# A change to a kernel

A Trainium2 kernel in raw Bass. Each change is traced through the code before it is run; then its result is given, and at the end why.

## The inputs

From the reference program:

~~~python
D_MODEL = 1024
BATCH = 1
SEQ = 256
DEPTH = 2
DEC_BATCH = 8
DEC_SEQ = 1
PAST_LEN = 2048
PAGE_SIZE = 128
POOL_WIDTH = D_MODEL // 2
LRU_WIDTH = D_MODEL - POOL_WIDTH
MIX_WIDTH = POOL_WIDTH + LRU_WIDTH
IN_WIDTH = POOL_WIDTH + 2 * LRU_WIDTH
POOL_WINDOWS = (2, 4, 8, 16)
N_POOL_GROUPS = len(POOL_WINDOWS)
POOL_GROUP_DIM = POOL_WIDTH // N_POOL_GROUPS
POOL_BUF = max(POOL_WINDOWS) - 1
N_LRU_HEADS = 8
LRU_HEAD_DIM = LRU_WIDTH // N_LRU_HEADS
CONV_WIDTH = 4
LRU_C = 8.0
D_FF = 128 * int(round(8 * D_MODEL / 3 / 128))
N_MOD = 9
ALPHA = (2 * DEPTH) ** 0.25
BETA = (8 * DEPTH) ** -0.25
LN_EPS = 1e-5
kernel_name = "hybrid_pool_rglru_macaron_deepnorm_step"
_drawn_inputs = setup_inputs
def setup_inputs(seed: int = 0) -> dict:
    key = jax.random.key(seed)
    ks = jax.random.split(key, 32)
    f32 = jnp.float32
    n = lambda k, s, sc: jax.random.normal(k, s, f32) * sc
    u = jax.random.uniform(ks[20], (DEPTH, LRU_WIDTH), f32, 0.9, 0.999)
    s = u ** (1.0 / LRU_C)
    lam = jnp.log(s) - jnp.log1p(-s)
    return {
        "x_prompt": n(ks[0], (BATCH, SEQ, D_MODEL), 1.0),
        "x_sample": n(ks[1], (DEC_BATCH, DEC_SEQ, D_MODEL), 1.0),
        "state_pool": n(ks[2], (DEPTH, DEC_BATCH, POOL_BUF, POOL_WIDTH), 1.0),
        "state_conv": n(ks[3], (DEPTH, DEC_BATCH, CONV_WIDTH - 1, LRU_WIDTH), 1.0),
        "state_rglru": n(ks[4], (DEPTH, DEC_BATCH, LRU_WIDTH), 0.5),
        "c_prompt": n(ks[5], (BATCH, D_MODEL), 1.0),
        "c_sample": n(ks[6], (DEC_BATCH, D_MODEL), 1.0),
        "w_ada": n(ks[7], (DEPTH, D_MODEL, N_MOD * D_MODEL), 0.1 * D_MODEL ** -0.5),
        "b_ada": n(ks[8], (DEPTH, N_MOD * D_MODEL), 0.01),
        "ffn1_wgu": n(ks[9], (DEPTH, D_MODEL, 2 * D_FF), D_MODEL ** -0.5),
        "ffn1_wdown": n(ks[10], (DEPTH, D_FF, D_MODEL), BETA * D_FF ** -0.5),
        "w_in": n(ks[11], (DEPTH, D_MODEL, IN_WIDTH), D_MODEL ** -0.5),
        "w_out": n(ks[12], (DEPTH, MIX_WIDTH, D_MODEL), BETA * MIX_WIDTH ** -0.5),
        "w_pool": n(ks[13], (DEPTH, N_POOL_GROUPS, POOL_GROUP_DIM, POOL_GROUP_DIM), POOL_GROUP_DIM ** -0.5),
        "pool_scale": 1.0 + n(ks[14], (DEPTH, POOL_WIDTH), 0.1),
        "conv_w": n(ks[15], (DEPTH, CONV_WIDTH, LRU_WIDTH), CONV_WIDTH ** -0.5),
        "conv_b": n(ks[16], (DEPTH, LRU_WIDTH), 0.01),
        "w_rg_a": n(ks[17], (DEPTH, N_LRU_HEADS, LRU_HEAD_DIM, LRU_HEAD_DIM), LRU_HEAD_DIM ** -0.5),
        "b_rg_a": n(ks[18], (DEPTH, LRU_WIDTH), 0.01),
        "w_rg_x": n(ks[19], (DEPTH, N_LRU_HEADS, LRU_HEAD_DIM, LRU_HEAD_DIM), LRU_HEAD_DIM ** -0.5),
        "b_rg_x": n(ks[21], (DEPTH, LRU_WIDTH), 0.01),
        "lru_lambda": lam,
        "ffn2_wgu": n(ks[22], (DEPTH, D_MODEL, 2 * D_FF), D_MODEL ** -0.5),
        "ffn2_wdown": n(ks[23], (DEPTH, D_FF, D_MODEL), BETA * D_FF ** -0.5),
        "ln_g": 1.0 + n(ks[24], (DEPTH, 3, D_MODEL), 0.02),
        "ln_b": n(ks[25], (DEPTH, 3, D_MODEL), 0.02),
    }
def setup_inputs(seed=0):
    import zlib
    import numpy as np
    out = dict(_drawn_inputs(seed))
    spreads = {}
    factors = {'b_rg_a': 26.194, 'b_rg_x': 8.0}
    for name, (base, spread) in spreads.items():
        noise = np.random.default_rng([zlib.crc32(name.encode()), seed]).standard_normal(out[name].shape)
        drawn = base * np.exp(spread * noise) if base else spread * noise
        out[name] = __import__('jax').numpy.asarray(drawn.astype(out[name].dtype))
    for name, factor in factors.items():
        out[name] = (out[name] * factor).astype(out[name].dtype)
    return out
~~~

## The kernel

This version passes the check below. Parts that the changes do not touch are left out, as marked.

~~~python
from contextlib import ExitStack
import concourse.bass as bass
from concourse import mybir
from concourse.alu_op_type import AluOpType as ALU
ACT = mybir.ActivationFunctionType
F32 = mybir.dt.float32
F32R = mybir.dt.float32r
AX_X = mybir.AxisListType.X
P = 128
SLOTS = 3
ADA_SLOTS = 4
WINDOWS = (2, 4, 8, 16)
VECTOR_STEPS = 174
class Own:
    def __init__(self, eng, sem):
        self.eng, self.sem, self.base, self.n = eng, sem, 0, 0
    def did(self, ins):
        ins.then_inc(self.sem, 1)
        self.n += 1
    def wait(self):
        self.eng.wait_ge(self.sem, self.base + self.n)
    def then(self, ins):
        self.did(ins)
        self.wait()
def trunk(nc: bass.Bass, x_prompt, x_sample, state_pool, state_conv, state_rglru, c_prompt, c_sample,
          w_ada, b_ada, ffn1_wgu, ffn1_wdown, w_in, w_out, w_pool, pool_scale, conv_w, conv_b,
          w_rg_a, b_rg_a, w_rg_x, b_rg_x, lru_lambda, ffn2_wgu, ffn2_wdown, ln_g, ln_b,
          y_prompt, y_sample, pool_prompt, conv_prompt, h_prompt, pool_sample, conv_sample, h_sample):
    DEPTH, D, _ = w_in.shape
    TP = x_prompt.shape[1]
    B = x_sample.shape[0]
    T = TP + B
    DT = D // P
    FT = ffn1_wdown.shape[1] // P
    WT = pool_scale.shape[1] // P
    BUF = state_pool.shape[2]
    CW = conv_w.shape[1]
    NMOD = w_ada.shape[2] // D
    HD = w_rg_a.shape[2]
    C = 1 + B
    ALPHA = (2 * DEPTH) ** 0.25
    EPS = 1e-5 / ALPHA ** 2
    LRU_C = 8.0
    assert (TP, DT, FT, WT, CW, HD, BUF) == (256, 8, 21, 4, 4, 64, 15)
    UP_UNITS, DOWN_UNITS, IN_UNITS, OUT_UNITS = FT, 12, 6, 6
    UNITS = 2 * (UP_UNITS + DOWN_UNITS) + IN_UNITS + OUT_UNITS
    UP = (0, UP_UNITS + DOWN_UNITS + IN_UNITS + OUT_UNITS)
    DOWN = (UP[0] + UP_UNITS, UP[1] + UP_UNITS)
    IN = DOWN[0] + DOWN_UNITS
    OUT = IN + IN_UNITS
    ROUNDS = UNITS // SLOTS
    assert UNITS % SLOTS == 0
    OUT_PLAN = [(0, 2, 0), (2, 3, 0), (5, 3, 0), (5, 3, 1), (2, 3, 1), (0, 2, 1)]
    S1, SC1, G1, S2, SC2, G2, S3, SC3, G3 = range(NMOD)
    CHUNKS = 4
    HALVES = 2
    PIECES = 4
    N_PARAM = 17
    with ExitStack() as ctx:
        def sb(name, shape, dt=F32, c=ctx):
            return c.enter_context(nc.sbuf_tensor(name, shape, dt))
        def sem(name):
            return ctx.enter_context(nc.semaphore(name))
# ... lines 64 to 78 left out
            ul = sb("ul", [P, WT, CW - 1 + T], c=c2)
            xc = sb("xc", [P, WT, T], c=c2)
            rg = sb("rg", [P, WT, T], c=c2)
            ig = sb("ig", [P, WT, T], c=c2)
# ... lines 83 to 99 left out
        last_ln = sb("last_ln", [P, 2, DT])
        spare = sb("spare", [P, 1])
        mod = sb("mod", [P, NMOD, DT, C])
# ... lines 103 to 112 left out
        pT = sb("pT", [P, NMOD * DT + 6 * DT])
# ... lines 114 to 118 left out
        small = sb("small", [P, WT, B])
        h0 = sb("h0", [P, WT, B])
        wp = sb("wp", [P, WT, P])
        wg = sb("wg", [P, 2, WT, P])
        bank = [ctx.enter_context(nc.psum_tensor(f"bank{i}", [P, 512], F32)) for i in range(8)]
        ADA_PART = (6, 7)
        ADA_OUT = [(6, 6)] * NMOD
        ADA_OUT[S1], ADA_OUT[SC1] = (3, 3), (6, 5)
        MEAN, VAR = 4, 5
        GATE_BANKS = (4, 5, 0, 1, 2, 3, 0, 1)
        bias_mod = pT[:, 0:NMOD * DT].rearrange("p (v m) -> p v m", v=NMOD)
        ln_gT = pT[:, NMOD * DT:NMOD * DT + 3 * DT].rearrange("p (v m) -> p v m", v=3)
        ln_bT = pT[:, NMOD * DT + 3 * DT:NMOD * DT + 6 * DT].rearrange("p (v m) -> p v m", v=3)
        pscT, cbT, baT, bxT, lamT = (qT[:, WT * i:WT * (i + 1)] for i in (0, 5, 6, 7, 8))
        cwT = qT[:, WT:5 * WT].rearrange("p (k m) -> p k m", k=CW)
        c8, nc8 = sp[:, 0], sp[:, 1]
        x_landed = sem("x_landed")
        c_landed = sem("c_landed")
        param_landed = sem("param_landed")
# ... lines 138 to 157 left out
        half_out = sem("half_out")
        mod_read = sem("mod_read")
# ... lines 160 to 175 left out
        xc_ready = sem("xc_ready")
# ... lines 177 to 198 left out
        vector_steps = sem("vector_steps")
# ... lines 200 to 207 left out
        def _(sync):
            with sync.Fori(0, DEPTH) as l:
                def slot_free(unit):
                    sync.wait_ge(lo_split, l * UNITS + unit + 1)
                def load_unit(unit, slot, halves):
                    slot_free(unit)
                    for dst, src in halves:
                        sync.dma_start(dst, src).then_inc(w_landed[slot], 16)
                def tiles(slot, c):
                    return raw[:, slot].rearrange("p (k c) -> p k c", c=c)
                def load_gate_up(f, tile, unit, slot):
                    half = raw[:, slot].rearrange("p (h k c) -> p h k c", h=2, c=P)
                    load_unit(unit, slot, [(half[:, h], gu_view[f][l, h, tile]) for h in range(2)])
                def load_down(f, pair, third, unit):
                    dst, src = tiles(third, 2 * P), down_view[f][l, third, pair]
                    load_unit(unit, third, [(dst[:, 0:4], src[:, 0:4]), (dst[:, 4:7], src[:, 4:7])])
                def load_ada(v, chunks=range(CHUNKS)):
                    for c in chunks:
                        sync.wait_ge(ada_used, l * (NMOD * CHUNKS) + (v * CHUNKS + c + 1))
                        sync.dma_start(ada_raw[:, c], ada_view[l, v, c // 2, c % 2]).then_inc(ada_landed[c], 16)
                def load_gate_ups(f, first, end=UP_UNITS // SLOTS):
                    with sync.Fori(first, end) as r:
                        for j in range(SLOTS):
                            load_gate_up(f, r * SLOTS + j, r * SLOTS + (UP[f] + j), j)
                def load_downs(f, first=0, end=DOWN_UNITS // SLOTS):
                    with sync.Fori(first, end) as pair:
                        for third in range(3):
                            load_down(f, pair, third, pair * SLOTS + (DOWN[f] + third))
                load_ada(S1)
                load_gate_up(0, 0, 0, 0)
                load_ada(SC1)
                load_gate_up(0, 1, 1, 1)
                load_gate_up(0, 2, 2, 2)
                load_gate_ups(0, 1, 4)
                load_ada(G1)
                load_gate_ups(0, 4)
                load_downs(0, 0, 2)
                load_ada(S2)
                load_downs(0, 2)
                load_ada(SC2)
                for i in range(IN_UNITS):
                    if i == 3:
                        load_ada(G2)
                    dst = tiles(i % SLOTS, 2 * P)
                    load_unit(IN + i, i % SLOTS, [(dst[:, 4 * k:4 * k + 4], in_view[l, i, :, 4 * k:4 * k + 4])
# ... lines 253 to 276 left out
        def _(pool):
# ... lines 278 to 280 left out
            pool.memset(eps[:], EPS).then_inc(consts, 1)
            pool.memset(wg[:], 0.0).then_inc(consts, 1)
            for g, w in enumerate(WINDOWS):
                pool.memset(inv_head[:, g, w - 1:16], 1.0 / w).then_inc(consts, 1)
# ... lines 285 to 294 left out
            with pool.Fori(0, DEPTH) as l:
                def load(dst, src):
                    pool.dma_start(dst, src).then_inc(param_landed, 16)
                lw = lambda a: a[l].rearrange("(r c) -> r c", c=P)
                nb, nl = NMOD * DT, 3 * DT
# ... lines 300 to 335 left out
        def _(pe):
            def transpose_rows(out, rows):
                return pe.transpose(out, rows, ident[0:rows.shape[0], 0:rows.shape[0]])
# ... lines 339 to 353 left out
            def layer(l):
                def unit_ready(unit):
                    pe.wait_ge(lo_split, l * UNITS + unit + (1 + SLOTS))
                def product(out, hi, lo, r_hi, r_lo, start, stop, done=None):
                    pe.matmul(out, hi, r_hi, start=start, stop=False)
                    pe.matmul(out, hi, r_lo, start=False, stop=False)
                    mm = pe.matmul(out, lo, r_hi, start=False, stop=stop)
                    if stop and done is not None:
                        mm.then_inc(done, 1)
                    return mm
                def weight(slot, i):
                    return w_hi[:, slot, i * P:(i + 1) * P], w_lo[:, slot, i * P:(i + 1) * P]
                def ada_part(v, h):
                    if h == 0 and v != SC1:
                        pe.wait_ge(mod_read, l * NMOD + (v + 1))
                    pe.wait_ge(part_ready, l * (NMOD * HALVES) + (v * HALVES + h + 1))
                    for k in range(DT):
                        c = 2 * h + k // 4
                        if k % 4 == 0:
                            pe.wait_ge(ada_landed[c], (l * NMOD + (v + 1)) * 16)
                        for g in range(4):
                            mm = pe.matmul(bank[ADA_PART[h]][32 * g:32 * g + 32, 0:P], cT[:, k, :],
                                           ada_raw[:, c, k % 4, g * P:(g + 1) * P], start=k == 0, stop=k == DT - 1,
                                           tile_position=(0, 32 * g))
                        if k % 4 == 3:
                            mm.then_inc(ada_used, 1)
                def ada_turn(v, h):
                    pe.wait_ge(part_ready, l * (NMOD * HALVES) + (v * HALVES + h + 3))
                    mm = pe.transpose(bank[ADA_OUT[v][h]][:, (h + 1) * P:(h + 2) * P], part[:, h], ident[:])
                    if h:
                        mm.then_inc(mod_out, 1)
                    elif v == SC1:
                        mm.then_inc(half_out, 1)
                def ada_rest(v):
                    ada_part(v, 1)
                    ada_turn(v, 0)
                    ada_turn(v, 1)
                def ada(v):
                    ada_part(v, 0)
                    ada_rest(v)
                def mean(i):
                    pe.wait_ge(sums_ready, l * 3 + (i + 1))
                    pe.matmul(bank[MEAN][:, 0:T], mean_w[:], zsum[:], start=True, stop=True).then_inc(stat_out, 1)
                def variance(i):
                    for m in range(DT):
                        if m % 2 == 0:
                            pe.wait_ge(squared, l * (3 * DT // 2) + (i * DT // 2 + m // 2 + 1))
                        mm = pe.matmul(bank[VAR][:, 0:T], mean_w[:], sq[:, m], start=m == 0, stop=m == DT - 1)
                    mm.then_inc(stat_out, 1)
                def turn_rows():
                    for b, src, a, n in ((2, up, TP, BUF + B), (3, ul, TP, CW - 1 + B), (4, hs, TP - 1, 1 + B)):
                        for m in range(WT):
                            t = pe.transpose(bank[b][0:n, m * P:(m + 1) * P], src[:, m, a:a + n], ident[:])
                        t.then_inc(rows_out, 1)
                def norm_beside(i, v, after):
                    ada_part(v, 0)
                    mean(i)
                    ada_rest(v)
                    variance(i)
                    ada_part(after, 0)
                    if i == 1:
                        turn_rows()
                    ada_part(after, 1)
                def keep_warm(n):
                    for _ in range(n):
                        pe.matmul(bank[ADA_PART[1]][:, 0:P], ident[:], ident[:], start=True, stop=True)
                def inputs_ready(first, k):
                    pe.wait_ge(m_ready, l * (3 * DT + 2) + (first + k + 1))
# ... lines 422 to 437 left out
                def feed_forward(f, vectors):
                    with pe.Fori(0, UP_UNITS // SLOTS) as r:
                        for j in range(SLOTS):
                            if j == 0 and f == 0:
                                pe.wait_ge(prep_read, l * 2 + 2)
                            if j == 1 and f == 1:
                                pe.wait_ge(rows_ready, l * 3 + 3)
                            unit_ready(r * SLOTS + (UP[f] + j))
                            turn = l * (2 * FT) + r * SLOTS + (f * FT + j + 1)
                            pe.wait_ge(gate_read, turn)
                            if j == 0:
                                pe.wait_ge(up_read, turn)
                                for k in range(DT):
                                    inputs_ready(f * (2 * DT + 2), k)
                                    product(bank[2 * j][:, 0:T], *weight(j, k), m_hi[:, k], m_lo[:, k],
                                            k == 0, k == DT - 1, gate_done)
                                    product(bank[2 * j + 1][:, 0:T], *weight(j, DT + k), m_hi[:, k], m_lo[:, k],
                                            k == 0, k == DT - 1, units_done)
                                continue
                            for k in range(DT):
                                product(bank[2 * j][:, 0:T], *weight(j, k), m_hi[:, k], m_lo[:, k],
                                        k == 0, k == DT - 1, gate_done)
                            pe.wait_ge(up_read, turn)
                            for k in range(DT):
                                product(bank[2 * j + 1][:, 0:T], *weight(j, DT + k), m_hi[:, k], m_lo[:, k],
                                        k == 0, k == DT - 1, units_done)
                    if f == 0:
                        ada_part(vectors[0], 0)
                        ada_part(vectors[0], 1)
                    for pair in range(4):
                        down_pair(f, pair, vectors[0])
                        if pair == 1 and len(vectors) > 1:
                            ada(vectors[1])
                ada(S1)
                ada_part(SC1, 0)
                pe.wait_ge(param_landed, (l + 1) * (16 * N_PARAM))
                for m in range(WT):
                    transpose_rows(bank[0][:, m * 120:(m + 1) * 120], s_rows[0:B * BUF, m * P:(m + 1) * P])
                for m in range(WT):
                    transpose_rows(bank[1][:, m * 32:(m + 1) * 32], r_rows[:, m * P:(m + 1) * P])
                transpose_rows(bank[1][:, 128:248], p_rows[0:120, :])
                transpose_rows(bank[1][:, 248:284], q_rows[0:36, :]).then_inc(prep_out, 1)
                ada_turn(SC1, 0)
                ada_part(SC1, 1)
                ada_turn(SC1, 1)
                feed_forward(0, [G1, S2])
                norm_beside(0, SC2, G2)
                def recurrence_gates():
                    pe.wait_ge(xc_ready, l + 1)
                    pe.wait_ge(gates_read, l * 2 + 1)
                    for i, b in enumerate(GATE_BANKS):
                        if i >= 6:
                            pe.wait_ge(sig_done, l * (2 * WT) + i - 3)
                        pe.matmul(bank[b][:, 0:T], wg[:, i // WT, i % WT, :], xc[:, i % WT, :],
                                  start=True, stop=True).then_inc(gate_mm, 1)
                for u in range(IN_UNITS):
                    if u == 1:
                        ada_turn(G2, 0)
                        ada_turn(G2, 1)
                    if u == 5:
                        recurrence_gates()
                        pe.wait_ge(sig_done, l * (2 * WT) + 2)
                    unit_ready(IN + u)
# ... lines 501 to 520 left out
                for i, (m0, n, kh) in enumerate(OUT_PLAN):
# ... lines 522 to 525 left out
                    if i == 2:
                        pe.wait_ge(mod_read, l * NMOD + (S3 + 2))
                    if i % 3 == 0:
                        inputs_ready(2 * DT, kh)
# ... lines 530 to 551 left out
        def _(act):
# ... lines 553 to 558 left out
            def layer(l):
                def split(unit, rounds, slot):
                    act.wait_ge(w_landed[slot], (l * ROUNDS + rounds + 1) * 32)
                    act.wait_ge(units_done, l * UNITS + unit + 1)
                    act.activation(w_hi[:, slot], raw[:, slot], ACT.Copy).then_inc(hi_split, 1)
                def split_at(unit):
                    split(unit, unit // SLOTS, unit % SLOTS)
                def ada_copy(v, halves=(0, 1)):
                    for h in halves:
                        act.wait_ge(ada_used, l * (NMOD * CHUNKS) + (v * CHUNKS + 2 * h + 2 + ADA_SLOTS))
                        act.activation(part[:, h], bank[ADA_PART[h]][:, 0:P], ACT.Copy).then_inc(part_ready, 1)
                def norm(i, v):
                    act.activation(spare[:], eps[:], ACT.Sqrt)
                    if v is not None:
                        ada_copy(v, (0,))
                    for g in range(DT // 2):
                        act.wait_ge(centred, l * (3 * DT // 2) + (i * DT // 2 + g + 1))
                        act.activation(sq[:, 2 * g:2 * g + 2], z[:, 2 * g:2 * g + 2], ACT.Square).then_inc(squared, 1)
                    if v is not None:
                        ada_copy(v, (1,))
                    act.wait_ge(stat_out, l * 6 + (2 * i + 2))
                    act.activation(rstd[:], bank[VAR][:, 0:T], ACT.Sqrt, bias=eps[:]).then_inc(std_ready, 1)
                def modulate(i, piece, m0=0, n=DT):
                    def full(m):
                        act.wait_ge(normed, l * (3 * DT) + (i * DT + m + 1))
                        act.activation(sq[:, m, 0:TP], z[:, m, 0:TP], ACT.Identity, scale=coef[:, 0, m, 0:1],
                                       bias=coef[:, 1, m, 0:1]).then_inc(m_full, 1)
                    def high(m):
                        act.wait_ge(m_full, l * (3 * DT) + (i * DT + m + 1))
                        act.activation(m_hi[:, m], sq[:, m], ACT.Copy).then_inc(m_hi_done, 1)
                    act.wait_ge(coef_ready, l * PIECES + (piece + 1))
                    full(m0)
                    act.wait_ge(sample_full, l * PIECES + (piece + 1))
                    high(m0)
                    full(m0 + 1)
                    for m in range(m0 + 2, m0 + n):
                        full(m)
                        high(m - 1)
                    high(m0 + n - 1)
                def feed_forward(f, vectors):
                    with act.Fori(0, UP_UNITS // SLOTS) as r:
                        for j in range(SLOTS):
                            n = UP[f] + j + 2
                            split(r * SLOTS + n, r + n // SLOTS, n % SLOTS)
                            turn = l * (2 * FT) + r * SLOTS + (f * FT + j + 1)
                            act.wait_ge(gate_done, turn)
                            act.activation(gate_act[:], bank[2 * j][:, 0:T], ACT.Silu).then_inc(gate_read, 1)
                            act.wait_ge(up_read, turn + 3)
                            act.activation(h_hi[:, r * SLOTS + j], h_full[:], ACT.Copy).then_inc(h_hi_done, 1)
                    ada_copy(vectors[0])
                    for i in range(DOWN_UNITS - (2 if f else 0)):
                        split_at(DOWN[f] + i + 2)
                        if i == 1 and f == 0:
                            act.wait_ge(lam_ready, l + 1)
                            act.activation(sp[:, 4], sp[:, 3], ACT.Exp).then_inc(lam_exp, 1)
                        if i == 5 and len(vectors) > 1:
                            ada_copy(vectors[1])
# ... lines 616 to 625 left out
                for i in range(IN_UNITS):
# ... lines 627 to 635 left out
                        o.then_inc(ul_copied, 1)
                    if i >= 4:
                        act.wait_ge(x_ready, l * (3 * DT) + 2 * DT)
                        act.wait_ge(units_done, l * UNITS + IN + i + 1 + SLOTS)
                        for j in range(2):
                            o = act.activation(z[:, WT + 2 * (i - 4) + j], bank[2 * (i % 3) + j][:, 0:T],
                                               ACT.Copy)
                        o.then_inc(gates_read, 1)
                    if i == 4:
                        for n, gb in enumerate(GATE_BANKS):
                            act.wait_ge(gate_mm, l * (2 * WT) + n + 1)
                            dst, b = ((rg, baT), (ig, bxT))[n // WT]
                            m = n % WT
                            act.activation(dst[:, m], bank[gb][:, 0:T], ACT.Sigmoid,
                                           bias=b[:, m:m + 1]).then_inc(sig_done, 1)
                        act.wait_ge(sig_done, (l + 1) * (2 * WT))
                        for m in range(WT):
                            act.activation(tt[:, m], rg[:, m], ACT.Tanh, scale=c8[:, m:m + 1])\
                               .then_inc(decay_done, 1)
                        for m in range(WT):
                            act.activation(av[:, m], rg[:, m], ACT.Exp, scale=nc8[:, m:m + 1])\
                               .then_inc(decay_done, 1)
                for g in range(WT):
# ... lines 659 to 662 left out
                act.activation(m_hi[:, 0:WT], z[:, 0:WT], ACT.Copy).then_inc(m_hi_done, 1)
                split_at(OUT + 1)
                ada_copy(S3, (0,))
                act.wait_ge(ratio_ready, l + 1)
                act.activation(rg[:], tt[:], ACT.Sqrt).then_inc(root_done, 1)
                ada_copy(S3, (1,))
                split_at(OUT + 2)
                act.wait_ge(gates_read, l * 2 + 2)
                act.activation(z[:, WT:], z[:, WT:], ACT.Gelu_apprx_tanh).then_inc(gelu_done, 1)
                act.wait_ge(ylru_done, l + 1)
                act.activation(m_hi[:, WT:], z[:, WT:], ACT.Copy).then_inc(m_hi_done, 1)
                for i in range(1, OUT_UNITS):
                    split_at(OUT + i + 2)
                norm(1, SC3)
                modulate(2, 3)
                feed_forward(1, [G3])
                norm(2, None)
            with act.Fori(0, DEPTH) as l:
                layer(l)
            for m in range(DT):
                act.wait_ge(normed, DEPTH * (3 * DT) + m + 1)
                act.activation(x[:, m], z[:, m], ACT.Identity, scale=ln_gT[:, 2, m:m + 1],
                               bias=ln_bT[:, 2, m:m + 1]).then_inc(final_x, 1)
        @block.vector
        def _(dve):
# ... lines 688 to 699 left out
            def layer(l):
                own.base, own.n = l * VECTOR_STEPS + prologue, 0
                def split(unit, slot):
                    dve.wait_ge(hi_split, l * UNITS + unit + 1)
                    dve.tensor_tensor(w_lo[:, slot], raw[:, slot], w_hi[:, slot].bitcast(F32), ALU.subtract)\
                       .then_inc(lo_split, 1)
                def half_turned(v, h):
                    return bank[ADA_OUT[v][h]][:, (h + 1) * P:(h + 2) * P]\
                        .rearrange("p (m c) -> p m c", c=32)[:, :, 0:C]
                def bias(v, m0, n):
                    return bias_mod[:, v, m0:m0 + n].unsqueeze(2).broadcast_to([P, n, C])
                def finish_vector(v):
                    dve.wait_ge(mod_out, l * NMOD + (v + 1))
                    if v == SC1:
                        dve.tensor_tensor(mod[:, v, 4:8], half_turned(v, 1), bias(v, 4, 4), ALU.add).then_inc(mod_read, 1)
                    else:
                        both = bank[ADA_OUT[v][0]][:, P:3 * P].rearrange("p (m c) -> p m c", c=32)[:, :, 0:C]
                        dve.tensor_tensor(mod[:, v], both, bias(v, 0, DT), ALU.add).then_inc(mod_read, 1)
                    if v in (G1, G2, G3):
                        factor = (1.0 if v == G2 else 0.5) / ALPHA
                        dve.wait_ge(mod_read, l * NMOD + (v + 2))
                        own.did(dve.tensor_scalar(mod[:, v], mod[:, v], factor, factor, ALU.mult, ALU.add))
                def coefficients(shift, scale, g, b, m0=0, n=DT):
                    own.wait()
                    t = slice(m0, m0 + n)
                    g, b = (a[:, t].unsqueeze(2).broadcast_to([P, n, C]) for a in (g, b))
                    own.then(dve.tensor_tensor(coef[:, 1, t], mod[:, scale, t], b, ALU.mult))
                    own.did(dve.tensor_tensor(coef[:, 1, t], coef[:, 1, t], mod[:, shift, t], ALU.add))
                    dve.tensor_tensor(coef[:, 0, t], mod[:, scale, t], g, ALU.mult).then_inc(coef_ready, 1)
                def modulate_samples(piece, m0=0, n=DT):
                    t = slice(m0, m0 + n)
                    dve.wait_ge(coef_ready, l * PIECES + (piece + 1))
                    own.then(dve.tensor_tensor(sq[:, t, TP:T], z[:, t, TP:T], coef[:, 0, t, 1:C], ALU.mult))
                    dve.tensor_tensor(sq[:, t, TP:T], sq[:, t, TP:T], coef[:, 1, t, 1:C], ALU.add)\
                       .then_inc(sample_full, 1)
                def split_input(i, m0=0, n=DT):
                    for m in range(m0, m0 + n):
                        dve.wait_ge(m_hi_done, l * (3 * DT + 2) + (m + 1 + (0, DT, 2 * DT + 2)[i]))
                        dve.tensor_tensor(m_lo[:, m], sq[:, m], m_hi[:, m].bitcast(F32), ALU.subtract)\
                           .then_inc(m_ready, 1)
                def residual(tiles, gate, read, first, last):
                    own.wait()
                    for m, b in tiles:
                        dve.wait_ge(x_ready, l * (3 * DT) + ({G1: 0, G2: DT, G3: 2 * DT}[gate] + m + 1))
                        own.did(dve.scalar_tensor_tensor(z[:, m, 0:TP], bank[b][:, 0:TP], mod[:, gate, m, 0:1],
                                                         x[:, m, 0:TP], ALU.mult, ALU.add))
# ... lines 746 to 760 left out
                def norm(i, shift=None, scale=None, units=()):
                    dve.wait_ge(stat_out, l * 6 + (2 * i + 1))
                    for g in range(DT // 2):
                        a = 2 * g
                        dve.tensor_tensor(z[:, a:a + 2], z[:, a:a + 2],
                                          bank[MEAN][:, 0:T].unsqueeze(1).broadcast_to([P, 2, T]),
                                          ALU.subtract).then_inc(centred, 1)
                    for unit in units:
                        split(unit, unit % SLOTS)
                    if scale is not None:
                        finish_vector(scale)
                        dve.wait_ge(mod_read, l * NMOD + (scale + 2))
                        coefficients(shift, scale, ln_gT[:, i], ln_bT[:, i])
                    dve.wait_ge(centred, (l * 3 + (i + 1)) * (DT // 2))
                    dve.wait_ge(std_ready, l * 3 + (i + 1))
                    own.did(dve.reciprocal(rstd[:], rstd[:]))
                    own.wait()
                    for m in range(DT):
                        o = dve.tensor_tensor(z[:, m, 0:TP], z[:, m, 0:TP], rstd[:, 0:TP], ALU.mult)
                        if m == 0:
                            own.did(o)
                            dve.tensor_tensor(z[:, :, TP:T], z[:, :, TP:T],
                                              rstd[:, TP:T].unsqueeze(1).broadcast_to([P, DT, B]), ALU.mult)\
                               .then_inc(normed, 1)
                            if scale is not None:
                                dve.wait_ge(normed, l * (3 * DT) + ((i + 1) * DT + 1))
                                modulate_samples(i + 2)
                        else:
                            o.then_inc(normed, 1)
                def negative_lambda():
                    own.did(dve.tensor_scalar(sp[:, 2], lamT, -1.0, None, ALU.mult))
                    own.wait()
                    dve.tensor_tensor(sp[:, 3], sp[:, 2], lamT, ALU.min).then_inc(lam_ready, 1)
                    dve.wait_ge(lam_ready, l + 1)
# ... lines 795 to 809 left out
                def feed_forward(f, gate, between):
                    with dve.Fori(0, UP_UNITS // SLOTS) as r:
                        for j in range(SLOTS):
                            n = UP[f] + j + 2
                            split(r * SLOTS + n, n % SLOTS)
                            turn = l * (2 * FT) + r * SLOTS + (f * FT + j + 1)
                            dve.wait_ge(units_done, l * UNITS + r * SLOTS + (UP[f] + j + 1 + SLOTS))
                            dve.wait_ge(gate_read, turn + 3)
                            dve.wait_ge(h_ready, turn)
                            dve.tensor_tensor(h_full[:], gate_act[:], bank[2 * j + 1][:, 0:T], ALU.mult)\
                               .then_inc(up_read, 1)
                            dve.wait_ge(h_hi_done, turn)
                            dve.tensor_tensor(h_lo[:, r * SLOTS + j], h_full[:],
                                              h_hi[:, r * SLOTS + j].bitcast(F32), ALU.subtract)\
                               .then_inc(h_ready, 1)
                    for i in range(DOWN_UNITS):
                        n = DOWN[f] + i + 2
                        if n < UNITS and i < DOWN_UNITS - 1:
                            split(n, n % SLOTS)
                        if i == 0 and f == 0:
                            negative_lambda()
                        if i == 1:
                            finish_vector(between[0])
                        if i == 3 and f == 0:
                            softplus()
                        if i == 5 and len(between) > 1:
                            finish_vector(between[1])
                        if i % 3 == 2:
                            pair = i // 3
                            dve.wait_ge(units_done, l * UNITS + (DOWN[f] + i + 1 + SLOTS))
                            residual([(2 * pair + i, 2 * (pair % 2) + i) for i in range(2)], gate,
                                     (pair_read, l * 8 + (f * 4 + pair + 1 + 2)), 0, DT - 1)
                split(0, 0)
                dve.wait_ge(prep_out, l + 1)
                own.did(dve.tensor_copy(pT[:], bank[1][:, 128:248]))
                own.wait()
                scales = bias_mod[:, SC1::SC2 - SC1]
                own.did(dve.tensor_scalar(scales, scales, 1.0, None, ALU.add))
                own.did(dve.tensor_copy(qT[:], bank[1][:, 248:284]))
                turned = bank[1][:, 0:WT * 32].rearrange("p (m r) -> p m r", r=32)
                for m in range(WT):
                    own.did(dve.tensor_copy(uls[:, m, :, 0:CW - 1],
                                            turned[:, m, 0:B * (CW - 1)].rearrange("p (b t) -> p b t", b=B)))
                dve.tensor_copy(h0[:], turned[:, :, 24:24 + B]).then_inc(prep_read, 1)
                for m in range(WT):
                    o = dve.tensor_copy(us[:, m, :, 0:BUF],
                                        bank[0][:, m * B * BUF:(m + 1) * B * BUF].rearrange("p (b t) -> p b t", b=B))
                    if m < WT - 1:
                        own.did(o)
                    else:
                        o.then_inc(prep_read, 1)
                dve.wait_ge(prep_read, (l + 1) * 2)
                finish_vector(S1)
                dve.wait_ge(half_out, l + 1)
                own.did(dve.tensor_tensor(mod[:, SC1, 0:4], half_turned(SC1, 0), bias(SC1, 0, 4), ALU.add))
                dve.wait_ge(mod_read, l * NMOD + (S1 + 2))
                coefficients(S1, SC1, last_ln[:, 0], last_ln[:, 1], 0, 4)
                modulate_samples(0, 0, 4)
                split_input(0, 0, 4)
                finish_vector(SC1)
                dve.wait_ge(mod_read, l * NMOD + (SC1 + 2))
                coefficients(S1, SC1, last_ln[:, 0], last_ln[:, 1], 4, 4)
                modulate_samples(1, 4, 4)
                split_input(0, 4, 4)
                dve.wait_ge(x_ready, l * (3 * DT) + DT)
                own.did(dve.tensor_copy(last_ln[:, 0], ln_gT[:, 2]))
                own.did(dve.tensor_copy(last_ln[:, 1], ln_bT[:, 2]))
# ... lines 877 to 880 left out
                own.did(dve.memset(up[:, :, 0:BUF], 0.0))
                own.did(dve.memset(ul[:, :, 0:CW - 1], 0.0))
                def convolve(tiles):
                    for m in tiles:
                        own.did(dve.tensor_scalar(xc[:, m, 0:TP], ul[:, m, 0:TP], cwT[:, 0, m:m + 1],
                                                  cbT[:, m:m + 1], ALU.mult, ALU.add))
                    own.wait()
                    for k in range(1, CW):
                        for m in tiles:
                            own.did(dve.scalar_tensor_tensor(xc[:, m, 0:TP], ul[:, m, k:k + TP], cwT[:, k, m:m + 1],
                                                             xc[:, m, 0:TP], ALU.mult, ALU.add))
                        own.wait()
                def convolve_samples():
                    taps = cwT.rearrange("p k m -> p m k").unsqueeze(2).broadcast_to([P, WT, B, CW])
                    own.then(dve.tensor_tensor(prod[:], uls[:], taps, ALU.mult))
                    own.then(dve.tensor_reduce(small[:], prod[:], AX_X, ALU.add))
                    dve.tensor_tensor(xc[:, :, TP:T], small[:], cbT.unsqueeze(2).broadcast_to([P, WT, B]), ALU.add)\
                       .then_inc(xc_ready, 1)
                def window_sums():
                    own.wait()
                    dve.wait_ge(up_copied, l * 2 + 2)
                    own.then(dve.tensor_tensor(win_a[:, :, 1:TP + BUF], up[:, :, 1:TP + BUF], up[:, :, 0:TP + BUF - 1],
                                               ALU.add))
                    for g, (dst, src) in ((1, (win_b, win_a)), (2, (win_a, win_b)), (3, (win_b, win_a))):
                        w = WINDOWS[g]
                        own.then(dve.tensor_tensor(dst[:, g:WT, w - 1:TP + BUF], src[:, g:WT, w - 1:TP + BUF],
                                                   src[:, g:WT, w // 2 - 1:TP + BUF - w // 2], ALU.add))
                def windows():
                    dve.wait_ge(x_ready, l * (3 * DT) + 2 * DT)
                    own.wait()
                    own.did(dve.tensor_copy(us[:, :, :, BUF], up[:, :, BUF + TP:]))
                    for g, w in enumerate(WINDOWS):
                        own.did(dve.scalar_tensor_tensor(z[:, g, 0:TP], (win_a, win_b)[g % 2][:, g, BUF:BUF + TP], 1.0 / w,
                                                         up[:, g, BUF:BUF + TP], ALU.mult, ALU.subtract))
                    own.wait()
                    for g, w in enumerate(WINDOWS):
                        own.did(dve.tensor_tensor(z[:, g, 0:16], (win_a, win_b)[g % 2][:, g, BUF:BUF + 16],
                                                  inv_head[:, g], ALU.mult))
                        own.did(dve.tensor_reduce(small[:, g], us[:, g, :, BUF + 1 - w:BUF + 1], AX_X, ALU.add))
                    own.wait()
                    own.did(dve.tensor_tensor(z[:, 0:WT, 0:16], z[:, 0:WT, 0:16], up[:, :, BUF:BUF + 16], ALU.subtract))
                    for g, w in enumerate(WINDOWS):
# ... lines 923 to 927 left out
                for i in range(4):
                    split(IN + i + 2, (IN + i + 2) % SLOTS)
                    if i < 2:
                        dve.wait_ge(units_done, l * UNITS + (IN + i + 1 + SLOTS))
                        own.did(dve.tensor_copy(up[:, 2 * i, BUF:BUF + T], bank[2 * i][:, 0:T]))
                        dve.tensor_copy(up[:, 2 * i + 1, BUF:BUF + T], bank[2 * i + 1][:, 0:T]).then_inc(up_copied, 1)
                own.wait()
                dve.wait_ge(ul_copied, l * 2 + 1)
                convolve((0, 1))
                dve.wait_ge(ul_copied, l * 2 + 2)
                own.then(dve.tensor_copy(uls[:, :, :, CW - 1], ul[:, :, CW - 1 + TP:]))
                convolve((2, 3))
                convolve_samples()
                finish_vector(G2)
                split(OUT, OUT % SLOTS)
                window_sums()
                windows()
                dve.wait_ge(sig_done, (l + 1) * (2 * WT))
                own.did(dve.tensor_tensor(ig[:], ig[:], xc[:], ALU.mult))
                dve.wait_ge(decay_done, (l + 1) * (2 * WT))
                own.then(dve.tensor_tensor(rg[:], av[:], av[:], ALU.mult))
                dve.scalar_tensor_tensor(tt[:], rg[:], 1.0, tt[:], ALU.add, ALU.mult).then_inc(ratio_ready, 1)
                own.did(dve.tensor_tensor(hs[:, :, TP:T], av[:, :, TP:T], h0[:], ALU.mult))
                dve.wait_ge(m_hi_done, l * (3 * DT + 2) + (2 * DT + 1))
# ... lines 952 to 956 left out
                for m in range(WT):
                    own.did(dve.tensor_tensor_scan(hs[:, m, 0:TP], av[:, m, 0:TP], ig[:, m, 0:TP], 0.0,
                                                   ALU.mult, ALU.add))
                own.then(dve.tensor_tensor(hs[:, :, TP:T], hs[:, :, TP:T], ig[:, :, TP:T], ALU.add))
                own.wait()
                finish_vector(S3)
                split(OUT + 2, (OUT + 2) % SLOTS)
                dve.wait_ge(gelu_done, l + 1)
                dve.tensor_tensor(z[:, WT:], z[:, WT:], hs[:], ALU.mult).then_inc(ylru_done, 1)
                dve.wait_ge(m_hi_done, l * (3 * DT + 2) + (2 * DT + 2))
                dve.tensor_tensor(m_lo[:, WT:], z[:, WT:], m_hi[:, WT:].bitcast(F32), ALU.subtract)\
                   .then_inc(m_ready, 1)
                for i, (m0, n, kh) in enumerate(OUT_PLAN):
                    if 0 < i < OUT_UNITS - 2:
                        split(OUT + i + 2, (OUT + i + 2) % SLOTS)
                    if kh:
                        dve.wait_ge(units_done, l * UNITS + (OUT + i + 1 + SLOTS))
                        residual([(m, m) for m in range(m0, m0 + n)], G2, (out_read, l * 3 + (i - 2)), 5, 1)
                def turn_rows():
                    for i, (b, n) in enumerate(((2, BUF + B), (3, CW - 1 + B), (4, 1 + B))):
                        dve.wait_ge(rows_out, l * 3 + i + 1)
                        dve.tensor_copy(s_rows[32 * i:32 * i + n, :], bank[b][0:n, :]).then_inc(rows_ready, 1)
                norm(1, S3, SC3, [UP[1], UP[1] + 1])
# ... lines 980 to 991 left out
_INS = ['x_prompt', 'x_sample', 'state_pool', 'state_conv', 'state_rglru', 'c_prompt', 'c_sample', 'w_ada', 'b_ada',
        'ffn1_wgu', 'ffn1_wdown', 'w_in', 'w_out', 'w_pool', 'pool_scale', 'conv_w', 'conv_b', 'w_rg_a', 'b_rg_a',
        'w_rg_x', 'b_rg_x', 'lru_lambda', 'ffn2_wgu', 'ffn2_wdown', 'ln_g', 'ln_b']
def kernel(**inputs):
# ... lines 996 to 1006 left out
    for name in _INS:
        a = _np.ascontiguousarray(inputs[name])
        arrays[f"in_{name}_dram"] = a
        args.append(nc.dram_tensor(f"in_{name}_dram", a.shape, _mybir.dt.from_np(a.dtype), kind="ExternalInput").ap())
    for i, shape in enumerate(outs):
        args.append(nc.dram_tensor(f"out_{i}_dram", shape, _mybir.dt.float32, kind="ExternalOutput").ap())
# ... lines 1013 to 1016 left out
~~~

## The check

Each version is built for the chip and then run in the instruction-level simulator with its race detector on. The run must end, and the outputs must be finite and agree with the reference within bounds. A version can fail by a data race, a semaphore race, a deadlock, NaN or inf, wrong values, a read of memory that it has not written, or a refusal by the build. The simulator fills memory that was never written with NaN and refuses most reads of bytes that still belong to an earlier tile.

## Change 1, to the kernel above

~~~diff
--- before.py
+++ after.py
@@ -10,7 +10,7 @@
 SLOTS = 3
 ADA_SLOTS = 4
 WINDOWS = (2, 4, 8, 16)
-VECTOR_STEPS = 174
+VECTOR_STEPS = 173
 class Own:
     def __init__(self, eng, sem):
         self.eng, self.sem, self.base, self.n = eng, sem, 0, 0
@@ -125,7 +125,7 @@
         ADA_OUT = [(6, 6)] * NMOD
         ADA_OUT[S1], ADA_OUT[SC1] = (3, 3), (6, 5)
         MEAN, VAR = 4, 5
-        GATE_BANKS = (4, 5, 0, 1, 2, 3, 0, 1)
+        GATES = ((0, 0, 4), (0, 1, 5), (1, 0, 0), (1, 1, 1), (0, 2, 2), (0, 3, 3), (1, 2, 0), (1, 3, 1))
         bias_mod = pT[:, 0:NMOD * DT].rearrange("p (v m) -> p v m", v=NMOD)
         ln_gT = pT[:, NMOD * DT:NMOD * DT + 3 * DT].rearrange("p (v m) -> p v m", v=3)
         ln_bT = pT[:, NMOD * DT + 3 * DT:NMOD * DT + 6 * DT].rearrange("p (v m) -> p v m", v=3)
@@ -238,9 +238,11 @@
                 load_ada(SC1)
                 load_gate_up(0, 1, 1, 1)
                 load_gate_up(0, 2, 2, 2)
-                load_gate_ups(0, 1, 4)
-                load_ada(G1)
-                load_gate_ups(0, 4)
+                for r in range(1, 1 + CHUNKS):
+                    for j in range(SLOTS):
+                        load_gate_up(0, r * SLOTS + j, r * SLOTS + j, j)
+                    load_ada(G1, (r - 1,))
+                load_gate_ups(0, 1 + CHUNKS)
                 load_downs(0, 0, 2)
                 load_ada(S2)
                 load_downs(0, 2)
@@ -469,7 +471,6 @@
                         if pair == 1 and len(vectors) > 1:
                             ada(vectors[1])
                 ada(S1)
-                ada_part(SC1, 0)
                 pe.wait_ge(param_landed, (l + 1) * (16 * N_PARAM))
                 for m in range(WT):
                     transpose_rows(bank[0][:, m * 120:(m + 1) * 120], s_rows[0:B * BUF, m * P:(m + 1) * P])
@@ -477,18 +478,20 @@
                     transpose_rows(bank[1][:, m * 32:(m + 1) * 32], r_rows[:, m * P:(m + 1) * P])
                 transpose_rows(bank[1][:, 128:248], p_rows[0:120, :])
                 transpose_rows(bank[1][:, 248:284], q_rows[0:36, :]).then_inc(prep_out, 1)
+                ada_part(SC1, 0)
                 ada_turn(SC1, 0)
                 ada_part(SC1, 1)
                 ada_turn(SC1, 1)
                 feed_forward(0, [G1, S2])
                 norm_beside(0, SC2, G2)
                 def recurrence_gates():
-                    pe.wait_ge(xc_ready, l + 1)
                     pe.wait_ge(gates_read, l * 2 + 1)
-                    for i, b in enumerate(GATE_BANKS):
+                    for i, (kind, m, b) in enumerate(GATES):
+                        if i in (0, 4):
+                            pe.wait_ge(xc_ready, l * 2 + i // 4 + 1)
                         if i >= 6:
                             pe.wait_ge(sig_done, l * (2 * WT) + i - 3)
-                        pe.matmul(bank[b][:, 0:T], wg[:, i // WT, i % WT, :], xc[:, i % WT, :],
+                        pe.matmul(bank[b][:, 0:T], wg[:, kind, m, :], xc[:, m, :],
                                   start=True, stop=True).then_inc(gate_mm, 1)
                 for u in range(IN_UNITS):
                     if u == 1:
@@ -642,11 +645,10 @@
                                                ACT.Copy)
                         o.then_inc(gates_read, 1)
                     if i == 4:
-                        for n, gb in enumerate(GATE_BANKS):
+                        for n, (kind, m, gate_bank) in enumerate(GATES):
                             act.wait_ge(gate_mm, l * (2 * WT) + n + 1)
-                            dst, b = ((rg, baT), (ig, bxT))[n // WT]
-                            m = n % WT
-                            act.activation(dst[:, m], bank[gb][:, 0:T], ACT.Sigmoid,
+                            dst, b = ((rg, baT), (ig, bxT))[kind]
+                            act.activation(dst[:, m], bank[gate_bank][:, 0:T], ACT.Sigmoid,
                                            bias=b[:, m:m + 1]).then_inc(sig_done, 1)
                         act.wait_ge(sig_done, (l + 1) * (2 * WT))
                         for m in range(WT):
@@ -669,9 +671,10 @@
                 split_at(OUT + 2)
                 act.wait_ge(gates_read, l * 2 + 2)
                 act.activation(z[:, WT:], z[:, WT:], ACT.Gelu_apprx_tanh).then_inc(gelu_done, 1)
+                split_at(OUT + 3)
                 act.wait_ge(ylru_done, l + 1)
                 act.activation(m_hi[:, WT:], z[:, WT:], ACT.Copy).then_inc(m_hi_done, 1)
-                for i in range(1, OUT_UNITS):
+                for i in range(2, OUT_UNITS):
                     split_at(OUT + i + 2)
                 norm(1, SC3)
                 modulate(2, 3)
@@ -846,6 +849,13 @@
                 scales = bias_mod[:, SC1::SC2 - SC1]
                 own.did(dve.tensor_scalar(scales, scales, 1.0, None, ALU.add))
                 own.did(dve.tensor_copy(qT[:], bank[1][:, 248:284]))
+                own.wait()
+                finish_vector(S1)
+                dve.wait_ge(half_out, l + 1)
+                own.did(dve.tensor_tensor(mod[:, SC1, 0:4], half_turned(SC1, 0), bias(SC1, 0, 4), ALU.add))
+                dve.wait_ge(mod_read, l * NMOD + (S1 + 2))
+                coefficients(S1, SC1, last_ln[:, 0], last_ln[:, 1], 0, 4)
+                modulate_samples(0, 0, 4)
                 turned = bank[1][:, 0:WT * 32].rearrange("p (m r) -> p m r", r=32)
                 for m in range(WT):
                     own.did(dve.tensor_copy(uls[:, m, :, 0:CW - 1],
@@ -859,12 +869,6 @@
                     else:
                         o.then_inc(prep_read, 1)
                 dve.wait_ge(prep_read, (l + 1) * 2)
-                finish_vector(S1)
-                dve.wait_ge(half_out, l + 1)
-                own.did(dve.tensor_tensor(mod[:, SC1, 0:4], half_turned(SC1, 0), bias(SC1, 0, 4), ALU.add))
-                dve.wait_ge(mod_read, l * NMOD + (S1 + 2))
-                coefficients(S1, SC1, last_ln[:, 0], last_ln[:, 1], 0, 4)
-                modulate_samples(0, 0, 4)
                 split_input(0, 0, 4)
                 finish_vector(SC1)
                 dve.wait_ge(mod_read, l * NMOD + (SC1 + 2))
@@ -887,8 +891,12 @@
                     own.wait()
                     for k in range(1, CW):
                         for m in tiles:
-                            own.did(dve.scalar_tensor_tensor(xc[:, m, 0:TP], ul[:, m, k:k + TP], cwT[:, k, m:m + 1],
-                                                             xc[:, m, 0:TP], ALU.mult, ALU.add))
+                            o = dve.scalar_tensor_tensor(xc[:, m, 0:TP], ul[:, m, k:k + TP], cwT[:, k, m:m + 1],
+                                                         xc[:, m, 0:TP], ALU.mult, ALU.add)
+                            if (k, m) == (CW - 1, WT - 1):
+                                o.then_inc(xc_ready, 1)
+                            else:
+                                own.did(o)
                         own.wait()
                 def convolve_samples():
                     taps = cwT.rearrange("p k m -> p m k").unsqueeze(2).broadcast_to([P, WT, B, CW])
@@ -936,8 +944,8 @@
                 convolve((0, 1))
                 dve.wait_ge(ul_copied, l * 2 + 2)
                 own.then(dve.tensor_copy(uls[:, :, :, CW - 1], ul[:, :, CW - 1 + TP:]))
+                convolve_samples()
                 convolve((2, 3))
-                convolve_samples()
                 finish_vector(G2)
                 split(OUT, OUT % SLOTS)
                 window_sums()
@@ -963,11 +971,12 @@
                 split(OUT + 2, (OUT + 2) % SLOTS)
                 dve.wait_ge(gelu_done, l + 1)
                 dve.tensor_tensor(z[:, WT:], z[:, WT:], hs[:], ALU.mult).then_inc(ylru_done, 1)
+                split(OUT + 3, (OUT + 3) % SLOTS)
                 dve.wait_ge(m_hi_done, l * (3 * DT + 2) + (2 * DT + 2))
                 dve.tensor_tensor(m_lo[:, WT:], z[:, WT:], m_hi[:, WT:].bitcast(F32), ALU.subtract)\
                    .then_inc(m_ready, 1)
                 for i, (m0, n, kh) in enumerate(OUT_PLAN):
-                    if 0 < i < OUT_UNITS - 2:
+                    if 1 < i < OUT_UNITS - 2:
                         split(OUT + i + 2, (OUT + i + 2) % SLOTS)
                     if kh:
                         dve.wait_ge(units_done, l * UNITS + (OUT + i + 1 + SLOTS))
~~~

### Trace

1. Hunks in order:
   - `VECTOR_STEPS` goes from 174 to 173 (semaphore `vector_steps`).
   - `GATE_BANKS` becomes `GATES` of (kind, tile, bank).
   - Sync: the `G1` chunks are spread over rounds 1 to 4 (`ada_raw`, `ada_landed`, `ada_used`).
   - PE: `ada_part(SC1, 0)` moves behind the prep transposes (banks 6, 0, 1).
   - PE and ACT gate loops: new order; `xc_ready` counts two per layer.
   - ACT and DVE: the split of `OUT + 3` moves up to beside `ylru_done`.
   - DVE: the `S1`/`SC1` first-half block moves in front of the `uls`/`h0`/`us` copies, with one added `own.wait()`.
   - DVE: the last op of `convolve` increments `xc_ready` instead of `vector_steps`, and `convolve_samples()` now precedes `convolve((2, 3))`.

2. Own count. `if (k, m) == (CW - 1, WT - 1): o.then_inc(xc_ready, 1)` hits only (3, 3), once per layer, in `convolve((2, 3))`. The moved block holds one `own.did`, two steps in `coefficients` and one in `modulate_samples`; these move without changing number. `own.wait()` adds none. 174 − 1 = 173, so `own.base` for layer 1 matches.

3. The (3, 3) op leaves the own chain: does a later DVE read of `xc[:, 3]` miss it? The reader is `ig[:] * xc[:]`, behind `dve.wait_ge(sig_done, (l + 1) * (2 * WT))`. All eight sigmoids need all eight gate matmuls, and the fifth waits for `xc_ready` at `l * 2 + 2`, which is that op. Closed. The op reads `xc[:, 3]` from k = 2, which the preceding `own.wait()` covers.

4. `xc_ready` values. Layer 0: `convolve_samples` gives 1, (3, 3) gives 2; layer 1 gives 3 and 4. PE waits `l * 2 + i // 4 + 1`: i = 0 for 1, i = 4 for 2; in layer 1 for 3 and 4. Both increments come from DVE, whose queue the Trainium skill's PSUM page calls strict FIFO. Moreover, the own waits inside `convolve` separate them: each k ends on an own count recorded behind the samples op.
   At value 1, gates 0 to 3 read `xc[:, 0]` and `xc[:, 1]` over all T columns. The prompt part is complete through the trailing `own.wait()` of `convolve((0, 1))`, and the sample part is the incrementing op. At value 2, tiles 2 and 3 are needed; tile 2's k = 3 op sits directly ahead of the incrementing op on the same engine, the same shape as `up_copied`, where the second of two copies signals. DVE applies one program to a streamed tile in queue order, so tile 2 ends before tile 3.

5. `convolve_samples` earlier: is its input ready? It reads `uls`. The history columns were copied under `own.did` at layer start, and column `CW - 1` is written by `own.then(...)` one line before, behind `ul_copied` at `l * 2 + 2`. `prod` and `small` have `own.then`. Its output columns TP:T are disjoint from the columns 0:TP that `convolve((2, 3))` writes.

6. Gate banks. The sequence is still 4, 5, 0, 1, 2, 3, 0, 1. i = 6 (bank 0) waits for `sig_done` 3, where n = 2 read bank 0; i = 7 waits for 4, where n = 3 read bank 1. Unit IN + 5 uses banks 4 and 5 and waits for `sig_done` 2, n = 0 and 1, which read those. `gates_read` still precedes every gate matmul. In ACT, `((rg, baT), (ig, bxT))[kind]` with `b[:, m:m + 1]` matches `wg[:, kind, m, :]`: old index 4 was kind 1, tile 0, the same mapping. Every (kind, m) pair appears once. Tanh runs only after all eight sigmoids.
   Can the gate chain stall? PE waits on `convolve((2, 3))`, which waits on own steps only; ACT waits on `gate_mm`. No cycle.

7. G1 loads. Rounds 1 to 4 cover units 3 to 14, and `load_gate_ups(0, 5)` covers rounds 5 and 6, units 15 to 20; seven rounds in all. `load_ada(G1, (c,))` waits for `l * 36 + 8 + c + 1`; with `ADA_SLOTS` counts initially this is SC1's chunk c used. PE uses all SC1 chunks before `feed_forward(0, ...)`. Can sync block behind a unit that needs a later chunk? G1 is consumed only after the whole up loop, and the up loop needs units, each of which follows no chunk wait gated by anything later than SC1. Chunk order 0..3 and `ada_landed[c]` counts are unchanged. Closed.

8. PE move. Removing `ada_part(SC1, 0)` from ahead of the transposes removes waits for `part_ready` 3 and `ada_landed`. Could banks 0 and 1 have needed them? `ada(S1)` ends with `ada_turn(S1, 1)`, waiting for `part_ready` at `l * 18 + 4`, which is stronger. `ada_landed` concerns weights only. The transposes keep their `param_landed` wait. Bank 6: `ada_part(SC1, 0)` still precedes `ada_turn(SC1, 0)`, which waits for `part_ready` 5, ACT's copy out of bank 6.

9. DVE block move. `finish_vector(S1)` reads bias from `pT`; the `pT` copy and the `scales` add both complete at the new `own.wait()`. `half_out` needs PE past the transposes and ACT's copy of half 0; neither needs `prep_read`, whose printed PE wait is in `feed_forward`, j == 0. ACT's layer start is left out; previously DVE also waited for `half_out` before giving `coef_ready`, so ACT must copy that half ahead of `modulate`.
   Are banks 0 and 1 preserved for the delayed copies? PE in the meantime writes banks 6 (`ada_part(SC1, 0)` and `ada_turn(SC1, 0)`), 7 (`ada_part(SC1, 1)`) and 5 (`ada_turn(SC1, 1)`). Its next write to bank 0 or 1 is behind `pe.wait_ge(prep_read, l * 2 + 2)`, which the last `us` copy completes. Does `modulate_samples` read a settled `z`? The previous layer's `normed` ops lie ahead of the `pT` copy on DVE, and `own.wait()` follows that copy. `last_ln` is rewritten only further down. Closed.

10. Split of OUT + 3. Counts: ACT splits OUT + 1, + 2, + 3, then i = 2..5 gives + 4 to + 7. DVE splits OUT, (left-out + 1), + 2, + 3, i = 2, 3 giving + 4, + 5, then `UP[1]` and the next. No unit is skipped or doubled, and both orders agree.
    Deadlock? ACT's split needs `units_done` at OUT + 4, unit OUT complete. `OUT_PLAN[0]` is (0, 2, 0): kh = 0, so `inputs_ready(2 * DT, 0)` needs `m_ready` 17, the pool half, from the left-out lines around `m_hi_done` 17, ahead of the scans. It does not need `ylru_done`. The load of OUT + 3 needs the split of OUT, done before `window_sums()`. `ada_copy(S3)` both halves precede, so a `load_ada` behind S3 cannot hold that load. ACT reaches the split ahead of its `ylru_done` wait, and DVE raises `ylru_done` ahead of its own split, so neither waits for the other in a ring. PE waits in lines 522 to 525 are left out.

11. Weighing: no fault appears in counts, banks or data order. The riskiest access is the delayed DVE read of banks 0 and 1, closed by `pe.wait_ge(prep_read, l * 2 + 2)`; next is the earlier split of OUT + 3, closed by kh = 0 in unit OUT. The forecast is a pass, with residual doubt over the left-out PE and ACT lines.

Verdict before the run: it passes the check (chance of passing: 86 in 100).

### Result

The version passed the check.

## Why change 1 passed

A near version failed with a data race:

~~~text
RaceCondition: Single-core race (core 0)
READ(pT) without proper synchronization with prior op WRITE(pT) which is DVE instruction #14, but this READ is only synchronized with DVE instructions through #13.
Prior Instruction I-5391 : DVE TensorScalarPtr wait:S[vector_steps]>=R[DVE_tmp_5388] out=[dt.float32@pT_set+8:[[120, 128], [24, 3], [1, 8]]] in=[dt.float32@pT_set+8:[[120, 128], [24, 3], [1, 8]], 1] op0=AluOpType.add reverse0=False op1=AluOpType.bypass reverse1=False apply_transpose=False is_tensor_scalar_addr=False is_scalar_tensor_tensor=False is_tensor_tensor_scan=False negate_second_output=False  update:S[vector_steps]++1
[cut]
~~~

From that version to this one:

~~~diff
--- before.py
+++ after.py
@@ -850,4 +850,5 @@
                 own.did(dve.tensor_scalar(scales, scales, 1.0, None, ALU.add))
                 own.did(dve.tensor_copy(qT[:], bank[1][:, 248:284]))
+                own.wait()
                 finish_vector(S1)
                 dve.wait_ge(half_out, l + 1)
~~~

The easiest place to break is the `S1`/`SC1` block on DVE, now in front of the `uls`, `h0` and `us` copies. In the old order `dve.wait_ge(prep_read, (l + 1) * 2)` stood before it. That wait is met only after the last `us` copy, which is queued behind the in-place `scales` add. The move takes that cover away.

`own.wait()` after the `qT` copy restores it, because the add and the copy both count in `own`. The near version lacks only that line. Its prior write is the `scales` add: offset 8 with `[24, 3], [1, 8]` is `SC1`, `SC2` and `SC3`. The earlier `own.wait()` covers only the `pT` copy, hence "through #13".

The printed part of the message does not name the reading instruction. Likely it is `bias(SC1, 0, 4)`, the first printed read of those elements; `finish_vector(S1)` reads vector 0, which the add does not write. `half_out` comes from PE and does not order the add. `own.wait()` in `coefficients` comes after the read.

The deciding rule comes from the message: a DVE read must be synchronized with the earlier DVE write. The Trainium skill's VectorE page also denies that DRAIN makes a same-engine read-after-write safe, but reports one intervening op removed the stale read; here two DVE instructions lie between. Harm on a chip from the near version is not run.

The trace in hindsight. The forecast was right. Step 9 decided it: "the pT copy and the scales add both complete at the new own.wait()". It named only `finish_vector(S1)` as reader and did not reach `bias(SC1, 0, 4)`, the likely racing read; the last step ranked the bank 0 and 1 copies as riskiest instead. The recount agrees: one own step fewer, 174 to 173 (the full count rests on left-out lines), `xc_ready` 1 to 4 over two layers, `part_ready` 3, 4 and 5, `m_ready` 17, and splits up to OUT + 7. Step 9 on ACT's layer start and step 10 on the pool half of `m_ready` and PE's waits rested on left-out lines; for the simulator the pass settles those doubts.

To carry over. When a DVE block moves ahead of copies whose semaphore wait used to precede it, list every earlier in-place write the block reads, by element range, and find the wait that now covers each one.
